# A change to a kernel

A Trainium2 kernel in Tile. Each change is traced through the code before it is run; then its result is given, and at the end why.

## The inputs

From the reference program:

~~~python
D_MODEL = 1024
BATCH = 1
SEQ = 512
DEPTH = 2
CHUNK = 64
N_MIXERS = 2
N_CONV_LAYERS = (DEPTH + 1) // 2
N_SSD_LAYERS = DEPTH // 2
N_MOD = 6
EPS = 1e-6
SC_WIDTH = 3
M_EXPAND = 2
M_D_INNER = M_EXPAND * D_MODEL
M_HEAD_DIM = 64
M_N_HEADS = M_D_INNER // M_HEAD_DIM
M_N_GROUPS = 8
M_HEADS_PER_GROUP = M_N_HEADS // M_N_GROUPS
M_D_STATE = 128
M_CONV_WIDTH = 4
M_CONV_DIM = M_D_INNER + 2 * M_N_GROUPS * M_D_STATE
M_IN_DIM = M_D_INNER + M_CONV_DIM + M_N_HEADS
SSD_CHUNK = CHUNK
D_FF = -(-8 * D_MODEL // (3 * 256)) * 256
kernel_name = "hybrid_shortconv_ssd_streaming_trunk"
_drawn_inputs = setup_inputs
def setup_inputs(seed: int = 0) -> dict:
    key = jax.random.key(seed)
    ks = jax.random.split(key, 20)
    f32 = jnp.float32
    nrm = lambda k, shape, scale: jax.random.normal(k, shape, f32) * scale
    dt_init = jnp.exp(jax.random.uniform(ks[11], (N_SSD_LAYERS, M_N_HEADS), f32,
                                         np.log(1e-3), np.log(1e-1)))
    return {
        "x": nrm(ks[0], (BATCH, SEQ, D_MODEL), 1.0),
        "c": nrm(ks[1], (BATCH, D_MODEL), 1.0),
        "ada_w": nrm(ks[2], (D_MODEL, DEPTH * N_MOD * D_MODEL), 0.5 * D_MODEL ** -0.5),
        "ada_b": nrm(ks[3], (DEPTH * N_MOD * D_MODEL,), 0.02),
        "norm_g": 1.0 + nrm(ks[4], (DEPTH, 4, D_MODEL), 0.02),
        "a_w_in": nrm(ks[5], (N_CONV_LAYERS, D_MODEL, 3 * D_MODEL), D_MODEL ** -0.5),
        "a_conv_w": nrm(ks[6], (N_CONV_LAYERS, SC_WIDTH, D_MODEL), SC_WIDTH ** -0.5),
        "a_w_out": nrm(ks[7], (N_CONV_LAYERS, D_MODEL, D_MODEL), D_MODEL ** -0.5),
        "m_w_in": nrm(ks[8], (N_SSD_LAYERS, D_MODEL, M_IN_DIM), D_MODEL ** -0.5),
        "m_conv_w": nrm(ks[9], (N_SSD_LAYERS, M_CONV_WIDTH, M_CONV_DIM), M_CONV_WIDTH ** -0.5),
        "m_conv_b": nrm(ks[10], (N_SSD_LAYERS, M_CONV_DIM), 0.02),
        "m_dt_bias": dt_init + jnp.log(-jnp.expm1(-dt_init)),
        "m_a_log": jnp.log(jax.random.uniform(ks[12], (N_SSD_LAYERS, M_N_HEADS), f32, 1.0, 16.0)),
        "m_d": 1.0 + nrm(ks[13], (N_SSD_LAYERS, M_N_HEADS), 0.1),
        "m_norm_g": 1.0 + nrm(ks[14], (N_SSD_LAYERS, M_D_INNER), 0.02),
        "m_w_out": nrm(ks[15], (N_SSD_LAYERS, M_D_INNER, D_MODEL), M_D_INNER ** -0.5),
        "f_w_in": nrm(ks[16], (DEPTH, D_MODEL, 2 * D_FF), D_MODEL ** -0.5),
        "f_w_out": nrm(ks[17], (DEPTH, D_FF, D_MODEL), D_FF ** -0.5),
    }
def setup_inputs(seed=0):
    import zlib
    import numpy as np
    out = dict(_drawn_inputs(seed))
    spreads = {}
    factors = {'norm_g': 2.715, 'm_conv_b': 8.0, 'm_d': 28.264, 'm_norm_g': 42.831}
    for name, (base, spread) in spreads.items():
        noise = np.random.default_rng([zlib.crc32(name.encode()), seed]).standard_normal(out[name].shape)
        drawn = base * np.exp(spread * noise) if base else spread * noise
        out[name] = __import__('jax').numpy.asarray(drawn.astype(out[name].dtype))
    for name, factor in factors.items():
        out[name] = (out[name] * factor).astype(out[name].dtype)
    return out
~~~

## The kernel

This version passes the check below. Parts that the changes do not touch are left out, as marked.

~~~python
from contextlib import ExitStack
import concourse.bass as bass
import concourse.tile as tile
from concourse import mybir
from concourse.masks import make_identity, make_upper_triangular
from concourse._compat import with_exitstack
F32 = mybir.dt.float32
F32R = mybir.dt.float32r
AF = mybir.ActivationFunctionType
ALU = mybir.AluOpType
AX = mybir.AxisListType
PSUM = bass.MemoryType.PSUM
DRAM = bass.MemoryType.DRAM
P = 128
T = 512
D = 1024
KD = D // P
DFF = 2816
NF = DFF // P
# ... lines 20 to 30 left out
PRODUCTS = (("A", "b11", "a11"), ("B", "b21", "a12"), ("C", "b22", "a12"), ("D", "b12", "s1"),
            ("A", "b22", "a11"), ("A", "b11", "a21"), ("A", "b21", "a22"))
@with_exitstack
def trunk_kernel(
# ... lines 35 to 37 left out
    m_conv_b, m_dt_bias, m_a_log, m_d, m_norm_g, m_w_out, f_w_in, f_w_out,
    out,
):
# ... lines 41 to 148 left out
    def ada_first(j, i, staged, cpad):
# ... lines 150 to 168 left out
        sums = small(2)
        dve.tensor_reduce(sums, pa[:, 256:512].rearrange("p (b g r) -> p b g r", b=2, r=32)[:, :, :, 0],
                          axis=AX.X, op=ADD)
        dve.tensor_add(m2, sums, b2)
# ... lines 173 to 177 left out
    def load_w(srcs, nk=KD, k0=0, later=None):
        st = wst_p.tile([P, 8, 256], F32, tag="wst", name="wst")
        o = 0
        for m, c0, n in srcs:
            dma(st[:, :nk, o:o + n], m[k0 * P:(k0 + nk) * P, c0:c0 + n].rearrange("(k p) f -> p k f", p=P))
            o += n
        res = []
        for b in range(o // P):
            w = whl_p.tile([P, 2, 8, P], F32R, tag="whl", name="whl")
            sw = st[:, :nk, b * P:(b + 1) * P]
            if later is None:
                split_w(sw, w, nk)
            else:
                later.append((lambda sw=sw, w=w: act.copy(w[:, 0, :nk, :], sw),
                              lambda sw=sw, w=w: dve.tensor_tensor(w[:, 1, :nk, :], sw,
                                                                   w[:, 0, :nk, :].bitcast(F32), SUB)))
            res.append(w)
        return res
    def load_wo(m, hf, k0, nk, later=None, stage=None):
        src = m[k0 * P:(k0 + nk) * P, hf * T:(hf + 1) * T].rearrange("(k p) f -> p k f", p=P)
# ... lines 198 to 201 left out
        for k in range(0, nk, 2):
# ... lines 203 to 208 left out
            if later is None:
                split_w(sk, w, 2)
            else:
                later.append(lambda sk=sk, w=w: split_w(sk, w, 2))
            res += [(k0 + k, w, 0), (k0 + k + 1, w, 1)]
        return res
    def load_rows(m, hf, k0, nk, stage=None):
        src = m[k0 * P:(k0 + nk) * P, hf * T:(hf + 1) * T].rearrange("(k p) f -> p k f", p=P)
# ... lines 217 to 220 left out
        else:
            raws = [stage() for _ in range(0, nk, 2)]
            for k, raw in enumerate(raws):
                dma(raw, src[:, 2 * k:2 * k + 2, :])
        def split(k, raw):
            w = whl_p.tile([P, 2, 2, T], F32R, tag="whl", name="whlo")
            split_w(raw, w, 2)
            return [(k0 + k, w, 0), (k0 + k + 1, w, 1)]
        return [lambda k=k, raw=raw: split(2 * k, raw) for k, raw in enumerate(raws)]
    def load_lead(srcs, tile4, later=None):
# ... lines 231 to 239 left out
        for b in range(o // P):
            parts = [tile4([P, 2, 4, P], F32R, "whl4") for _ in range(2)]
            for i, w in enumerate(parts):
                def op(w=w, src=st[:, 4 * i:4 * i + 4, b * P:(b + 1) * P]):
                    split_w(src, w, 4)
                if later is None:
                    op()
                else:
                    later.append(op)
# ... lines 249 to 263 left out
    def in_chunk(w, h):
        pst = mm_ps("ip")
        mm_chunk(pst, w, h)
        return pst
# ... lines 268 to 315 left out
""".split()
    LATE = 3
    def out_begin(s, w, get_act, K, gg, xn_tile, first, lead, after, stage=None, ys=None, held=None, values=(),
# ... lines 319 to 322 left out
        def mm_tiles(hf, ks, tiles, get=get_act):
            for k, wt, kk in ks:
                a = get(k)
                for t in tiles:
                    tk = slice(t * P, (t + 1) * P)
                    pst = ys[hf][t]
                    for i, (al, wl) in enumerate(((0, 0), (0, 1), (1, 0))):
# ... lines 330 to 350 left out
        class Boundary:
            def __init__(self, tail):
                self.tail = tail
# ... lines 354 to 361 left out
            def m0(self, _, t):
                mm_tiles(0, self.tail[0], [t])
            def m1a(self, _, t):
                mm_tiles(1, self.tail[1][:2], [t])
            def m1b(self, _, t):
                mm_tiles(1, self.tail[1][2:], [t])
# ... lines 368 to 468 left out
        def finish(tail=None, ws=None, hooks=()):
            if tail == ():
                return mm_tiles
            bd = Boundary(tail or [load_wo(w, 0, K - 2, 2), load_wo(w, 1, K - 4, 4)])
# ... lines 473 to 497 left out
    class Units:
        FACTORS = {"P1": ("X", 0, "A"), "P2": ("X", 4, "B"), "P3": ("S", 0, "C"), "P4": ("Z", 4, "A"),
                   "P5": ("Y", 0, "C"), "P6": ("Y", 4, "A"), "P7": ("Z", 0, "A")}
        FIRST = ("P1", "P5", "P2")
        def __init__(self, w1, h, tq, sums_w, s_tile, raw_at, gates, raw_done, count):
            self.w1, self.h, self.tq, self.sums_w = w1, h, tq, sums_w
            self.s_tile, self.raw_at, self.gates, self.raw_done, self.count = s_tile, raw_at, gates, raw_done, count
            self.staged, self.wts, self.banks, self.outs = {}, {}, {}, {}
        def cols(self, u, f, kh=None):
            c0 = u % 2 * DFF + (4 + u // 2 * 2 + f) * P
            rows = slice(0, D) if kh is None else slice(kh * T, (kh + 1) * T)
            return self.w1[rows, c0:c0 + P].rearrange("(k p) f -> p k f", p=P)
# ... lines 510 to 549 left out
        def moving(self, q, k, hl):
# ... lines 551 to 554 left out
            i = ("P5", "P6", "P7", "P4").index(q)
            return self.tq[i // 2][:, i % 2, hl, k, :]
        def product(self, u, q):
            kind, k0, r = self.FACTORS[q]
            if q in self.FIRST:
                self.banks[r, u] = (aux_ps if r == "B" else mm_ps)(f"s{r}")
            dst, w = self.banks[r, u][:, HALVES[0]], self.wts[kind, u]
            for k in range(4):
                for i, (wl, al) in enumerate(((0, 0), (0, 1), (1, 0))):
                    pe.matmul(dst, w[:, wl, k0 + k, :], self.moving(q, k, al), skip_group_check=True,
                              start=q in self.FIRST and k == 0 and i == 0, stop=k == 3 and i == 2)
# ... lines 566 to 582 left out
        def c22(self, u):
            o, (lo, hi) = self.out_of(u, 1), HALVES
            dve.scalar_tensor_tensor(o[:, hi], self.banks["A", u][:, lo], -1.0, o[:, hi], MUL, SUB)
            if u % 2 == 0:
                act.activation(o[:, hi], o[:, hi], AF.Silu)
        def c21(self, u):
            o, f, lo = self.out_of(u, 1), 5 + u // 2 * 2, HALVES[0]
            act.activation(o[:, lo], self.banks["A", u][:, lo], AF.Copy if u % 2 else AF.Silu, scale=-1.0)
            if u % 2:
                dve.tensor_mul(o, o, self.gates[f])
                self.raw_done(f)
            else:
                self.gates[f] = o
    class Values:
# ... lines 597 to 615 left out
        def sums(self, b):
            va, vb, k, (lo, hi) = self.va, self.vb[b], self.half[b], HALVES
            dve.tensor_tensor(va[:, k, hi], vb[:, :, hi], va[:, k, hi], SUB)
            dve.tensor_add(vb[:, :, hi], vb[:, :, hi], va[:, k, lo])
# ... lines 620 to 638 left out
    with ExitStack() as ph:
        sums_p, first_p = ExitStack(), ExitStack()
        gx = ph.enter_context(tc.tile_pool(name="gx", bufs=1, side="right", reuse_waits="tile"))
        ada_p.append(sums_p.enter_context(tc.tile_pool(name="adap", bufs=3, side="right", reuse_waits="tile")))
# ... lines 643 to 664 left out
        def lead_load(kp, step=2):
            st = lead_src[kp] = wst_p.tile([P, 2, 768], F32, tag="wst", name="wst_l")
            for k in range(0, 2, step):
                yield
                for i, c0 in enumerate((D, 2 * D, 0)):
# ... lines 670 to 715 left out
        def ffn_lead(i, tile4):
            w1 = f_w_in[i]
            return [lambda later=None, c0=c0: load_lead([(w1, c0, 256)], tile4, later) for c0 in (0, DFF, 256)]
        def all_of(loads):
            return lambda: [w for load in loads for w in load()]
        def ffn_after(i):
            return lambda: load_w([(f_w_in[i], DFF + 256, 256)])
        with tc.manual_schedule(engines={PE_ENGINE, mybir.EngineType.SP, mybir.EngineType.Activation,
# ... lines 724 to 793 left out
            def step(name):
# ... lines 795 to 829 left out
                elif name[:2] == "k0" and name[2] in "abc":
# ... lines 831 to 865 left out
            splits, ws, acts, us, ggs = [], [], [], {}, []
            t0 = {}
            def load_pair(p):
                jp, kind = 2 + p // 3 * 2, (1, 2, 0)[p % 3]
                ws.extend(load_w([(w_in0, kind * D + jp * P, 256)], later=splits))
            def split(k):
                for op in splits[k]:
# ... lines 873 to 923 left out
            def w_prep(i):
                w = w_c[i] = whl_p.tile([P, 2, 2, T], F32R, tag="whl", name="whlo")
                for p in range(2):
                    src = b_(PRODUCTS[i][1], p)
                    act.copy(w[:, 0, p, :], src)
                    dve.tensor_tensor(w[:, 1, p, :], src, w[:, 0, p, :].bitcast(F32), SUB)
            def a_prep(i):
                a = a_c[i] = tile4([P, 2, 2, 256], F32R, "ao")
                for p in range(2):
                    src = a_(PRODUCTS[i][2], p)
                    act.copy(a[:, 0, p, :], src)
                    dve.tensor_tensor(a[:, 1, p, :], src, a[:, 0, p, :].bitcast(F32), SUB)
            def bank(r, t):
                return ys_c["ABCD".index(r) // 2][{"A": 2, "B": 0, "C": 0, "D": 2}[r] + t]
            def product(i):
                r = PRODUCTS[i][0]
                if bank(r, 0) is None:
                    hf, t = "ABCD".index(r) // 2, {"A": 2, "B": 0, "C": 0, "D": 2}[r]
                    ys_c[hf][t:t + 2] = [(aux_ps, mm_ps)[hf](f"y{hf}{t + q}") for q in range(2)]
                for sub in range(2):
                    tk = slice(sub * P, (sub + 1) * P)
                    for p in range(2):
                        for k, (al, wl) in enumerate(((0, 0), (0, 1), (1, 0))):
                            pe.matmul(bank(r, sub), a_c[i][:, al, p, tk], w_c[i][:, wl, p, :],
                                      start=i < 4 and p == 0 and k == 0, stop=False, skip_group_check=True)
# ... lines 949 to 958 left out
            def square_begin():
                w_prep(2)
# ... lines 961 to 963 left out
            early = {7: begin_sums, 8: lambda: row_sums("a21", "a11", "a21", SUB), 9: lambda: a_prep(1),
                     10: lambda: a_prep(3), 11: lambda: a_prep(0), 12: sums_end, 13: lambda: a_prep(2),
                     14: lambda: (a_prep(4), a_prep(5)), 15: lambda: (w_prep(1), a_prep(6)), 16: lambda: (square_begin(), row_split()), 17: lambda: w_prep(0)}
            for name in OPENING.split():
                step(name)
            for p in range(2):
                load_pair(p)
# ... lines 971 to 981 left out
            tiles = []
# ... lines 983 to 985 left out
            for k in range(18):
                i, jp = k % 6, 2 + k // 6 * 2
                if k % 2 == 0 and k < 14:
                    load_pair(k // 2 + 2)
# ... lines 990 to 994 left out
                elif k == 12:
                    for p in range(2):
                        add_(b_("b12", p), b_("b11", p))
                tiles.append(in_chunk(ws[k], h))
                if i == 0 and k:
                    lows.append(gate_b(jp - 1, tiles[k - 1]))
                elif i in (1, 2):
                    gate_c(jp + i - 1, tiles[k - 1])
                elif i in (3, 4):
                    gate_v(jp + i - 3, tiles[k - 1])
                    taps(jp + i - 3)
                elif i == 5:
                    lows.append(gate_b(jp, tiles[k - 1]))
# ... lines 1008 to 1030 left out
            product(1)
            w_prep(3)
            product(2)
# ... lines 1034 to 1038 left out
            lows.append(gate_b(KD - 1, tiles[17]))
# ... lines 1040 to 1042 left out
            for p in range(2):
                add_(b_("b21", p), b_("b22", p))
                pool.tensor_tensor(b_("b11", p), b_("b22", p), b_("b11", p), SUB)
            product(0)
# ... lines 1047 to 1050 left out
            product(3)
# ... lines 1052 to 1055 left out
            w_prep(5)
            ws0 = lead[0](todo[0])
            product(4)
            for t in range(2):
                dve.tensor_tensor(pd[:, t, :], pd[:, t, :], bank("A", t), SUB)
            plain(0, row45[:1], (0, 1))
            w_prep(6)
            product(5)
            tail = [load_wo(w_out0, 0, KD - 2, 2, todo[3], ada_tile)]
            ws0 += lead[1](todo[1])
            tail.append(load_wo(w_out0, 1, KD - 4, 4, todo[4], ada_tile))
            ws0 += lead[2](todo[2])
            for t in range(2):
                dve.tensor_add(bank("C", t), bank("C", t), pd[:, t, :])
            for t in range(2):
                act.activation(less[:, t, :], bank("A", t), AF.Copy, scale=-1.0)
            plain(0, row45[1:], (0, 1))
            for op in lows + todo[0]:
                op()
            product(6)
            for t in range(2):
                dve.tensor_add(bank("D", t), bank("D", t), less[:, t, :])
            plain(0, row45, (2, 3))
            for op in todo[3] + todo[4] + todo[1] + todo[2]:
                op()
            madds = ada_begin(3)
            put_off, quarters[:] = quarters[:], []
# ... lines 1083 to 1089 stand in the diff
        s_first = [ffp.tile([P, 2, 4, P], F32R, tag="ffx", name="wss")]
        tq = [ffp.tile([P, 2, 2, 4, 256], F32R, tag="ffa", name="tq0")]
        s_first.append(ffp.tile([P, 2, 4, P], F32R, tag="ffy", name="wss"))
        tq.insert(0, sa.tile([P, 2, 2, 4, 256], F32R, tag="wxa", name="tq1"))
        sums_w = sa.tile([P, 2, 2, 4, P], F32, tag="wxb", name="sg")
        raw1 = sa.tile([P, 4, T], F32, tag="raw1", name="raw1")
        raw3, raw2 = [sa.tile([P, 4, T], F32, tag=f"raw{q}", name=f"raw{q}") for q in (3, 2)]
        s1t = sa.tile([P, NS // 2, 256], F32, tag="s1t", name="s1t")
        raw = [sa.tile([P, 4, T], F32, tag="raw0", name="raw0"), raw1, raw2, raw3]
        wx, ff4 = [], []
        def s_tile(u):
            return s_first[u] if u < 2 else ffp.tile([P, 2, 4, P], F32R, tag="ff" + "xy"[u % 2], name="wss")
        def ff_tile(f):
            if f < NS + 4:
                if not ff4:
                    ff4.append(ffp.tile([P, 4, 2, T], F32R, tag="ffa", name="ff4"))
                return ff4[0][:, f - NS]
            return ffp.tile([P, 2, T], F32R, tag="ff" + "xy"[f % 2], name=f"ff{f}")
        lead_p = []
        def tile4l(shape, dtype, name):
            return lead_p[0].tile(shape, dtype, tag="b", name=name)
        xns = []
        def xn_lead():
            xn = xns.pop(0)
            return xn[:, 0, :], xn[:, 1, :]
        ssd_lead = [lambda later, srcs=srcs: load_lead([(wm_in, c0, n) for c0, n in srcs], tile4l, later)
                    for srcs in (((DIN, P), (DIN + P, P)), ((2 * DIN, P), (2 * DIN + D, P)), ((0, P), (P, P)))]
        h, lead_ps, rest, more = begun
        acts, ws, splits, gates, lows, todo, ggs = {}, list(more), [(), ()], {}, [], [], []
        w2 = f_w_out[0]
        ys, held, bank = [[None] * 4, [None] * 4], {}, {}
        def load_pair(p):
            ws.extend(load_w([(f_w_in[0], p % 2 * DFF + (4 + p // 2 * 2) * P, 256)], later=splits))
        def gate(f, pst):
            gates[f] = t2("g")
            act.activation(gates[f], pst, AF.Silu)
# ... lines 1126 to 1136 left out
        def up(f, pst):
            g = gates[f]
            if f < NS:
                dve.tensor_mul(raw[f // 4][:, f % 4, :], pst, g)
                raw_done(f)
                return
            a = acts[f] = ff_tile(f)
            dve.tensor_mul(g, pst, g)
            act.copy(a[:, 0, :], g)
            lows.append(lambda: dve.tensor_tensor(a[:, 1, :], g, a[:, 0, :].bitcast(F32), SUB))
        def low_parts(n=None):
            while lows and n != 0:
                lows.pop(0)()
                n = None if n is None else n - 1
# ... lines 1151 to 1156 left out
        def sums(n):
            for _ in range(n):
                have = len(fins)
                next(madds, None)
                if len(fins) > have:
                    todo.append(ada_end(have))
# ... lines 1163 to 1188 left out
        at = {item: q for q, item in enumerate(seq)}
# ... lines 1190 to 1193 left out
        def plain_load(hf, k0, src):
            dma(src, w2[k0 * P:(k0 + 2) * P, hf * T:(hf + 1) * T].rearrange("(k p) f -> p k f", p=P))
            return src
        def w_prep(item):
            w = w_of[item] = whl_p.tile([P, 2, 2, T], F32R, tag="whl", name="whlo")
            if item[0] == "p":
                split_w(plain[item[1:3]], w, 2)
                return
            (i, p), _ = tiles_s[item[1]]
            name = PRODUCTS[i][1]
            if p not in w4 and name[2] == "1":
                todo_w = [(slice(0, 2), wx[p // 2][:, :, int(name[1]) - 1, :])]
            else:
                todo_w = [(q, b_(name, p + q)) for q in range(2)]
            for sl, src in todo_w:
                act.copy(w[:, 0, sl, :], src)
                dve.tensor_tensor(w[:, 1, sl, :], src, w[:, 0, sl, :].bitcast(F32), SUB)
        def a_prep(item):
            if item[0] == "p":
                return
            a = a_of[item] = ao_p[0].tile([P, 2, 2, 256], F32R, tag="ao", name="ao")
            (i, p), _ = tiles_s[item[1]]
            src = a_(PRODUCTS[i][2], p, 2)
            act.copy(a[:, 0], src)
            dve.tensor_tensor(a[:, 1], src, a[:, 0].bitcast(F32), SUB)
            if i == 0:
                dve.tensor_tensor(a_("a11", p, 2), a_("s1", p, 2), a_("a11", p, 2), SUB)
            elif i == 1:
                dve.tensor_add(a_("a12", p, 2), a_("a12", p, 2), a_("a11", p, 2))
        def product(item):
            for sub in range(2):
                for q, (i, p) in enumerate(tiles_s[item[1]]):
                    r = PRODUCTS[i][0]
                    if (r, sub) not in bank:
                        bank[r, sub] = (aux_ps if r in "AB" else mm_ps)(f"c{r}")
                        hf, t = {"B": (0, 0), "A": (0, 2), "C": (1, 0), "D": (1, 2)}[r]
                        ys[hf][t + sub] = bank[r, sub]
                        first = True
                    else:
                        first = False
                    w, a, tk = w_of[item], a_of[item], slice(sub * P, (sub + 1) * P)
                    for k, (wl, al) in enumerate(((0, 0), (1, 0), (0, 1))):
                        pe.matmul(bank[r, sub], a[:, al, q, tk], w[:, wl, q, :], start=first and k == 0,
                                  stop=False, skip_group_check=True)
        def behind(q):
            for t in range(2):
# ... lines 1240 to 1247 left out
                elif q == at["s", 6 * per - 1]:
                    held[1, 2 + t] = c22[:, t, :]
                    act.activation(c22[:, t, :], bank["A", t], AF.Copy, scale=-1.0)
            for p in range(n_s):
# ... lines 1252 to 1255 left out
                if q == 9 + p:
                    dve.tensor_tensor(b_("b11", p), b_("b22", p), b_("b11", p), SUB)
        with tc.manual_schedule(engines={PE_ENGINE, mybir.EngineType.SP, mybir.EngineType.Activation,
                                         mybir.EngineType.DVE, mybir.EngineType.Pool}):
            part_of = Units(f_w_in[0], h, tq, sums_w, s_tile, lambda f: raw[f // 4][:, f % 4, :], gates,
                            raw_done, UN1)
# ... lines 1262 to 1266 left out
            part_of.fetch(0)
            rest(0)
            gate(0, lead_ps[0])
# ... lines 1270 to 1273 left out
            sums(2)
# ... lines 1275 to 1281 left out
            for b in range(2):
                vs.sums(b)
            gate(1, lead_ps[1])
            rest(3)
            for b, k in enumerate(vs.half):
                vs.hi(1, vs.vb[b][:, :, hi_], k, -1.0)
                vs.lo(1, vs.vb[b][:, :, hi_], k, -1.0)
            rest(4)
            gate(2, lead_ps[4])
            vs.hi(2, va[:, :, hi_])
            vs.lo(2, va[:, :, hi_])
            part_of.fetch(1)
            part_of.split_x(0)
            part_of.sum_y(0)
            rest(5)
            gate(3, lead_ps[5])
            acc = [in_chunk(more[0], h)]
            up(0, lead_ps[2])
            part_of.split_y(0)
            up(1, lead_ps[3])
            acc.append(in_chunk(more[1], h))
            part_of.sum_s(0)
            part_of.split_s(0)
            vs.fours()
            up(2, acc[0])
            values = []
# ... lines 1308 to 1321 stand in the diff
                    un.c12(v)
                else:
                    up(3, acc[1])
                un.low_x(u + 1)
                if u:
                    un.product(v, "P7")
                un.keep(u, "A", 0, lo_)
                un.product(u, "P5")
                if u:
                    un.c22(v)
                low_parts(1)
                un.product(u, "P2")
                un.keep(u, "C", 1, hi_)
                if u:
                    un.product(v, "P4")
# ... lines 1337 to 1343 stand in the diff
                    un.sum_y(u + 1)
                    un.sum_s(u + 1)
                un.product(u, "P6")
                if u:
                    un.c21(v)
# ... lines 1349 to 1355 stand in the diff
                un.keep(u, "A", 0, hi_)
                if not end:
# ... lines 1358 to 1397 stand in the diff
                if half == 0:
                    st = pair_st[k] = wst_p.tile([P, 8, 256], F32, tag="wst", name="wst")
                    for i in range(2):
                        w = ws[k + i] = whl_p.tile([P, 2, 8, P], F32R, tag="whl", name="whl")
                        src = st[:, :, i * P:(i + 1) * P]
                        splits[k + i] = (lambda w=w, src=src: act.copy(w[:, 0], src),
                                         lambda w=w, src=src: dve.tensor_tensor(w[:, 1], src,
                                                                                w[:, 0].bitcast(F32), SUB))
                c0 = (k - 2) // 2 % 2 * DFF + (4 + (k - 2) // 4 * 2) * P
                dma(pair_st[k][:, 4 * half:4 * half + 4, :],
                    f_w_in[0][half * T:(half + 1) * T, c0:c0 + 256].rearrange("(k p) f -> p k f", p=P))
            for k in range(k0, last + 1):
                if k - k % 2 + 4 <= last:
                    load_pair_at(k - k % 2 + 4, k % 2)
                if k < k0 + 6:
                    for i in (0, 2):
                        x_load((k - k0) % 3, i + (k - k0) // 3)
                if k in (last - 2, last - 1):
                    xy_load(n_s - 2 + k - last + 2)
                tiles[k] = in_chunk(ws[k], h)
                for step in todo:
                    next(step, None)
                q, j = divmod(k - 3, 4)
                if j < 2:
                    gate(4 + 2 * q + j, tiles[k - 1])
                else:
                    up(2 + 2 * q + j, tiles[k - 1])
                for op in splits.get(k + 2, ()):
                    op()
                low_parts()
                sums({last - 3: 2, last - 1: 2, last: 0}.get(k, 1))
                if k == 2 * NF - 12:
                    ggs.append(make_gg(1, gg_tile))
                if k == last - 1:
# ... lines 1432 to 1437 left out
                    gotp = ph.enter_context(tc.tile_pool(name="gotp", bufs=1, side="right", reuse_waits="tile"))
                    c22 = gotp.tile([P, 2, T], F32, tag="c22", name="c22")
                if k >= last - 1:
                    w_prep(seq[k - last + 1])
                    a_prep(seq[k - last + 1])
            w_prep(seq[2])
            a_prep(seq[2])
            up(NF - 1, tiles[last])
# ... lines 1446 to 1449 left out
            for p in range(n_s):
                add_(b_("b12", p), b_("b11", p))
            w_prep(seq[3])
            low_parts()
            leads, lead_ops, tail_w = [], [], [[], []]
            tails = ((0, NF - 2), (1, NF - 4), (1, NF - 2))
            def tail_split(i):
                hf, k0 = tails[i]
                w = whl_p.tile([P, 2, 2, T], F32R, tag="whl", name="whlo")
                split_w(plain[hf, k0], w, 2)
                tail_w[hf] += [(k0 + kk, w, kk) for kk in range(2)]
            for q, item in enumerate(seq):
                if item[0] == "s":
                    product(item)
# ... lines 1464 to 1472 left out
                if q + 4 < len(seq):
                    w_prep(seq[q + 4])
                if q + 3 < len(seq):
                    a_prep(seq[q + 3])
                if q == 27:
# ... lines 1478 to 1482 left out
                    for xn, (hf, k0) in zip(xns, tails):
                        plain[hf, k0] = plain_load(hf, k0, xn)
# ... lines 1485 to 1521 left out
    with ExitStack() as ph:
# ... lines 1523 to 1605 left out
        class Group:
            def __init__(self, g):
# ... lines 1608 to 1611 left out
                self.later = []
            def split(self, i):
                for part in self.later[i]:
                    part()
            def weights(self, i):
                g, later = self.g, self.later
                if i == 0:
                    self.wx = load_w([(wm_in, DIN + g * 256, 256)], later=later)
                elif i == 1:
                    self.wbc = load_w([(wm_in, 2 * DIN + g * P, P), (wm_in, 2 * DIN + D + g * P, P)],
                                      later=later)
                else:
                    self.wz = load_w([(wm_in, g * 256, 256)], later=later)
# ... lines 1625 to 1632 left out
            def project_z(self, q, pst=None):
                if q == 0:
                    self.zs = [st1(f"zs{i}", 1) for i in range(2)]
                if pst is None:
                    pst = in_chunk(self.wz[q], h)
# ... lines 1638 to 1751 left out
            def sums(self):
                self.ssg = aux_ps("ssg")
                if self.g == NG - 1:
                    pe.matmul(self.ssg, ones, self.accg, start=True, stop=True)
                else:
                    for i in range(2):
                        pe.matmul(self.ssg, ones_r, self.sqs[:, i, :], start=i == 0, stop=i == 1)
# ... lines 1759 to 1775 left out
        def late_sums():
# ... lines 1777 to 1789 left out
            for i, q0 in enumerate(sets):
# ... lines 1791 to 1833 left out
        def w_rows():
# ... lines 1835 to 1837 left out
            for p in range(NPS):
                add_(b_("b12", p), b_("b11", p))
# ... lines 1840 to 1845 left out
        def w_prep(i):
            w = w_of[i] = whl_p.tile([P, 2, 2, T], F32R, tag="whl", name="whlo")
            for p in range(NPS):
                src = b_(PRODUCTS[i][1], p)
                act.copy(w[:, 0, p, :], src)
                dve.tensor_tensor(w[:, 1, p, :], src, w[:, 0, p, :].bitcast(F32), SUB)
        def a_prep(i, tile):
            a = a_of[i] = tile([P, 2, NPS, 256], F32R, "ao")
            for p in range(NPS):
                src = a_(PRODUCTS[i][2], p)
                act.copy(a[:, 0, p, :], src)
                dve.tensor_tensor(a[:, 1, p, :], src, a[:, 0, p, :].bitcast(F32), SUB)
        def ys_tile(shape, dtype, name):
            return ysp.tile(shape, dtype, tag="ys", name=name)
        def product(i):
            r = PRODUCTS[i][0]
            for sub in range(2):
                bank, tk = ys_out["ABCD".index(r) // 2][{"A": 2, "B": 0, "C": 0, "D": 2}[r] + sub], \
                    slice(sub * P, (sub + 1) * P)
                for p in range(NPS):
                    for k, (al, wl) in enumerate(((0, 0), (0, 1), (1, 0))):
                        pe.matmul(bank, a_of[i][:, al, p, tk], w_of[i][:, wl, p, :],
                                  start=i < 4 and p == 0 and k == 0, stop=False, skip_group_check=True)
        def out_bank(r, t):
            return ys_out["ABCD".index(r) // 2][{"A": 2, "B": 0, "C": 0, "D": 2}[r] + t]
        def sums(dst, x, y, op):
            for p in range(NPS):
                dve.tensor_tensor(a_(dst, p), a_(x, p), a_(y, p), op)
        with tc.manual_schedule(engines={PE_ENGINE, mybir.EngineType.Activation, mybir.EngineType.DVE}):
# ... lines 1875 to 1887 left out
            nxt.later[1][0]()
            next(dts)
            nxt.later[1][1]()
# ... lines 1891 to 1910 left out
            nxt.later[2][0]()
            next(convs[2])
            nxt.later[2][1]()
# ... lines 1914 to 1954 left out
            cur.sums()
            for g in range(1, NG - 1):
# ... lines 1957 to 1963 left out
                nxt.later[3][0]()
# ... lines 1965 to 1968 left out
                nxt.later[3][1]()
                nxt.weights(2)
                nxt.later[4][0]()
# ... lines 1972 to 1980 left out
                nxt.later[4][1]()
                nxt.later[5][0]()
# ... lines 1983 to 1990 left out
                if nn:
                    nn.weights(0)
                    nn.later[0][0]()
# ... lines 1994 to 1998 left out
                nxt.later[5][1]()
# ... lines 2000 to 2002 left out
                if nn:
                    nn.later[0][1]()
# ... lines 2005 to 2009 left out
                else:
                    ys_out[0] = [mm_ps(f"y0{t}") for t in range(2)]
                    w_prep(1)
                    a_prep(1, ys_tile)
                nxt.project_z(1)
                cur.sums()
# ... lines 2016 to 2021 left out
            def between():
                for op in ops[-4:]:
                    op()
                product(1)
# ... lines 2026 to 2048 left out
            sums("s1", "a21", "a22", SUB)
            rows_1 += load_rows(wm_out, 1, 4, 4)
            w_prep(3)
            a_prep(3, ys_tile)
            w_prep(0)
            cur.step_cc()
            next(parts[0])
            a_prep(0, ys_tile)
# ... lines 2057 to 2068 left out
            sums("a21", "a11", "a21", SUB)
            sums("a11", "s1", "a11", SUB)
            sums("a12", "a12", "a11", ADD)
            w_prep(2)
            a_prep(2, ys_tile)
# ... lines 2074 to 2076 left out
            product(3)
            cur.sums()
# ... lines 2079 to 2082 left out
            product(0)
            for op in next(parts[1]):
                op()
            w_prep(4)
            a_prep(4, ys_tile)
# ... lines 2088 to 2091 left out
            product(2)
# ... lines 2093 to 2098 left out
            product(4)
# ... lines 2100 to 2102 left out
            for p in range(NPS):
                dve.tensor_tensor(b_("b11", p), b_("b22", p), b_("b11", p), SUB)
            w_prep(5)
            a_prep(5, ys_tile)
# ... lines 2107 to 2109 left out
            product(5)
            w_prep(6)
            a_prep(6, ys_tile)
# ... lines 2113 to 2125 left out
            product(6)
            for t in range(2):
                dve.tensor_add(out_bank("D", t), out_bank("D", t), less[:, t, :])
            tail = [ends[0][0]()]
# ... lines 2130 to 2136 left out
            tail.append([w for part in ends[1] for w in part()])
            for op in todo[4:]:
                op()
            begun = parts[2](tail, leads)
    with ExitStack() as ph:
# ... lines 2142 to 2144 left out
        w1, w2 = f_w_in[1], f_w_out[1]
# ... lines 2146 to 2152 left out
        unit_of = {p: i for i, u in enumerate(units) for p in u}
# ... lines 2154 to 2156 left out
        def w2_tile(i):
            n = len(units[i])
            if i < 3:
                t = fb.tile([P, n, 2, D], F32, tag=f"w2t{i}", name=f"w2t{i}")
            else:
                t = wst_p.tile([P, 1, 2, D], F32, tag="wst", name="w2s")
            rows_of[i] = (t[:, :, 0, :], t[:, :, 1, :])
        def w2_load(i, *names):
            u = units[i]
            for name in names:
                r, c = int(name[1]) - 1, int(name[2]) - 1
                dma(b_(i, name), w2_rows(u[0], len(u))[:, :, r, c * T:(c + 1) * T])
# ... lines 2169 to 2171 left out
        def a_(name, p, n=1):
            if name == "s1":
                return s1t[:, p:p + n, :]
            c = int(name[2]) - 1
            v = raw[:, 2 * p:2 * (p + n), :].rearrange("p (i c) t -> p i c t", c=2)
            return v[:, :, c, slice(0, 256) if name[1] == "1" else slice(256, T)]
        def gate(f, pst):
            gates[f] = t2("g")
            act.activation(gates[f], pst, AF.Silu)
        pending = []
        def raw_done(f):
            if f % 4 == 3:
                p, n = f // 2 - 1, 2
            elif f == NF - 1:
                p, n = f // 2, 1
            else:
                return
            pending.append(lambda: dve.tensor_tensor(a_("s1", p, n), a_("a21", p, n), a_("a22", p, n), SUB))
            pending.append(lambda: dve.tensor_tensor(a_("a21", p, n), a_("a11", p, n), a_("a21", p, n), SUB))
        def s13(n=1):
            for op in pending[:n]:
                op()
            del pending[:n]
# ... lines 2195 to 2201 stand in the diff
        split_x, split_y, split_z, split_s = part_of.split_x, part_of.split_y, part_of.split_z, part_of.split_s
        sum_y, sum_s, wts = part_of.sum_y, part_of.sum_s, part_of.wts
        c11, c12, c21, c22 = part_of.c11, part_of.c12, part_of.c21, part_of.c22
        even = list(range(NP))
        odd = [4, 0, 1, 2, 3] + list(range(5, NP))
        turns = [odd if i in (1, 3) else even for i in range(7)]
        parts = []
        for run in ((0, 1, 2, 3, 4), (5,), (6,)):
            steps = [(i, p) for i in run for p in turns[i]]
            parts += [steps[k:k + 2] for k in range(0, len(steps), 2)]
        NT = len(parts)
        w_of, a_of = {}, {}
        def w_prep(n):
            w = whl_p.tile([P, 2, 2, T], F32R, tag="whl", name="whlo")
            part = parts[n]
            us = {unit_of[p] for _, p in part}
            if len(us) == 1 and len(part) == 2:
                todo = [(slice(0, 2), b_(us.pop(), PRODUCTS[part[0][0]][1]))]
            else:
                todo = [(slice(q, q + 1), b_(unit_of[p], PRODUCTS[i][1])[:, units[unit_of[p]].index(p):][:, :1])
                        for q, (i, p) in enumerate(part)]
            for sl, srcw in todo:
                act.copy(w[:, 0, sl, :], srcw)
                dve.tensor_tensor(w[:, 1, sl, :], srcw, w[:, 0, sl, :].bitcast(F32), SUB)
            w_of[n] = w
        def a_prep(n):
            a = fo.tile([P, 2, 2, 256], F32R, tag="ao", name="ao")
            part = parts[n]
            if len(part) == 2 and part[0][0] == part[1][0] and part[1][1] == part[0][1] + 1:
                todo = [(slice(0, 2), part[0], 2)]
            else:
                todo = [(slice(q, q + 1), st, 1) for q, st in enumerate(part)]
            for sl, (i, p), m in todo:
                srca = a_(PRODUCTS[i][2], p, m)
                act.copy(a[:, 0, sl, :], srca)
                dve.tensor_tensor(a[:, 1, sl, :], srca, a[:, 0, sl, :].bitcast(F32), SUB)
            for _, (i, p), m in todo:
                if i == 0:
                    dve.tensor_tensor(a_("a11", p, m), a_("s1", p, m), a_("a11", p, m), SUB)
                elif i == 1:
                    dve.tensor_add(a_("a12", p, m), a_("a12", p, m), a_("a11", p, m))
            a_of[n] = a
        bank = {}
        def products(tiles):
            for sub in range(2):
                for n in tiles:
                    for q, (i, p) in enumerate(parts[n]):
# ... lines 2249 to 2254 left out
                        for k, (hl, al) in enumerate(((0, 0), (1, 0), (0, 1))):
                            pe.matmul(bank[r][sub], a[:, al, q, tk], w[:, hl, q, :],
                                      start=first and k == 0, stop=last and k == 2, skip_group_check=True)
        with tc.manual_schedule(engines={PE_ENGINE, mybir.EngineType.SP, mybir.EngineType.Activation,
                                         mybir.EngineType.DVE, mybir.EngineType.Pool}):
            def t1(i):
                add_(b_(i, "b12"), b_(i, "b11"))
            def t3(p):
                i = unit_of[p]
                q = units[i].index(p)
                dve.tensor_tensor(b_(i, "b11", q), b_(i, "b22", q), b_(i, "b11", q), SUB)
# ... lines 2266 to 2275 left out
            gate(0, lead_ps[0])
# ... lines 2277 to 2287 left out
            for b, k in enumerate(vs.half):
                vs.sums(b)
                vs.hi(1, vb[b][:, :, HI], k, -1.0)
            gate(1, lead_ps[1])
            vs.hi(2, va[:, :, HI])
            rest(3)
            for b, k in enumerate(vs.half):
                vs.lo(1, vb[b][:, :, HI], k, -1.0)
            vs.lo(2, va[:, :, HI])
            fetch(1)
            rest(4)
            gate(2, lead_ps[4])
            split_x(0)
            sum_y(0)
            rest(5)
            gate(3, lead_ps[5])
            acc = in_chunk(more[0], h)
            up(0, lead_ps[2])
            split_y(0)
            up(1, lead_ps[3])
            acc2 = in_chunk(more[1], h)
            sum_s(0)
            split_s(0)
            up(2, acc)
            t_four(0)
            for u in range(UN):
                v = u - 1
                last = u == UN - 1
                if u + 2 <= UN:
# ... lines 2317 to 2323 stand in the diff
                    c12(v)
                else:
                    t_four(1)
                    up(3, acc2)
                part_of.low_x(u + 1)
                if u:
                    product(v, "P7")
                keep(u, "A", 0, LO)
                product(u, "P5")
                if u:
                    c22(v)
                    s13()
                product(u, "P2")
                keep(u, "C", 1, HI)
                if u:
                    product(v, "P4")
                c11(u)
                split_z(u)
                if not last:
                    sum_y(u + 1)
                    sum_s(u + 1)
                product(u, "P6")
                if u:
                    c21(v)
# ... lines 2348 to 2354 stand in the diff
                keep(u, "A", 0, HI)
                if not last:
                    split_s(u + 1)
            u = UN - 1
            w2_tile(0)
            w2_load(0, "b11", "b21")
# ... lines 2361 to 2395 stand in the diff
                rows_of[i] = (ht[2 * (i - 5)], ht[2 * (i - 5) + 1])
            late = range(5, len(units))
            for i in late:
                w2_load(i, "b11")
            w2_load(3, "b21")
            w2_load(4, "b21")
            for i in late:
                w2_load(i, "b21")
            for i in (1, 3, 4, *late):
                w2_load(i, "b22", "b12")
            for n in (2, 3):
                w_prep(n)
            a_prep(2)
            for i in (0, 2, 1, *range(3, len(units))):
                t1(i)
            st = [{"s2": small(2), "s1": small(1), "b1": small(1)} for _ in range(4)]
            spare = {n: rows_of[i][0][:, 0, T:] for n, i in
                     (("junk", 3), ("gg0", 5), ("gg1", 6), ("c22_0", 7), ("c22_1", 8))}
            gg = (spare["gg0"], spare["gg1"])
            got = {}
            def square(t, part, src):
                act.activation(spare["junk"], src, AF.Square, accum_out=st[t]["s2"][:, part:part + 1])
            def mean(t):
# ... lines 2419 to 2430 left out
            def behind(n):
# ... lines 2432 to 2465 left out
                for i, u in enumerate(units):
# ... lines 2467 to 2473 left out
            for n in range(NT - 3):
# ... lines 2475 to 2485 left out
                if n + 4 < NT:
                    w_prep(n + 4)
                if n + 3 < NT:
                    a_prep(n + 3)
# ... lines 2490 to 2507 left out
_INS = ['x', 'c', 'ada_w', 'ada_b', 'norm_g', 'a_w_in', 'a_conv_w', 'a_w_out', 'm_w_in', 'm_conv_w',
        'm_conv_b', 'm_dt_bias', 'm_a_log', 'm_d', 'm_norm_g', 'm_w_out', 'f_w_in', 'f_w_out']
_OUTS = [((1, 512, 1024), 'float32')]
def kernel(**inputs):
# ... lines 2512 to 2522 left out
    for i, (shape, dtype) in enumerate(_OUTS):
# ... lines 2524 to 2530 left out
~~~

## The check

Each version is built for the chip and then run in the instruction-level simulator with its race detector on. The run must end, and the outputs must be finite and agree with the reference within bounds. A version can fail by a data race, a semaphore race, a deadlock, NaN or inf, wrong values, a read of memory that it has not written, or a refusal by the build. The simulator fills memory that was never written with NaN and refuses most reads of bytes that still belong to an earlier tile. Tile gives a tile its slot at its first write; tiles of one tag take their slots in the order in which the code first writes them, while other ready work may be reordered; a deadlock over slots is found when the kernel is built.

## Change 1, to the kernel above

~~~diff
--- before.py
+++ after.py
@@ -1083,7 +1083,7 @@
             begun = parts[2](tail, ws0, {"lo0_7": (madds, madds), "lo1_3": (madds,)})
             quarters[:] = put_off
         first_p.close()
-        UN1 = 12
+        UN1 = 13
         ffp = ph.enter_context(tc.tile_pool(name="ffp", bufs=1, reuse_waits="tile"))
         st_p = ExitStack()
         sa = st_p.enter_context(tc.tile_pool(name="sa", bufs=1, reuse_waits="tile"))
@@ -1308,14 +1308,14 @@
             finish = out_begin(1, w2, lambda k: acts[k], NF, ggs, xn_lead, "aux", None,
                                lambda: None, ys=ys, held=held, values=values)[2]
             plain_tiles = finish(())
-            un, fu, pp = part_of, 4 + UN1, UN1 + 2
+            un, fu, pp = part_of, 3 + UN1, UN1 + 1
             for u in range(UN1):
                 v = u - 1
                 end = u == UN1 - 1
                 if not end:
                     un.fetch(u + 2)
                 else:
-                    more_n = load_w([(f_w_in[0], (fu + 1) * P, P), (f_w_in[0], DFF + fu * P, P)], later=splits)
+                    more_n = load_w([(f_w_in[0], DFF + (fu + 1) * P, P)], later=splits)
                 un.product(u, "P1")
                 un.high_x(u + 1)
                 if u:
@@ -1337,7 +1337,7 @@
                 un.c11(u)
                 for step in todo:
                     next(step, None)
-                if u and u % 2 == 0:
+                if u and (u % 2 == 0 or u > 6):
                     sums(1)
                 un.split_z(u)
                 if not end:
@@ -1349,7 +1349,6 @@
                 if end:
                     for op in splits[2]:
                         op()
-                    more_n += load_w([(f_w_in[0], DFF + (fu + 1) * P, P)], later=splits)
                 else:
                     un.split_y(u + 1)
                 un.product(u, "P3")
@@ -1358,40 +1357,30 @@
                     un.split_s(u + 1)
             u = UN1 - 1
             load_pair(pp)
+            load_pair(pp + 1)
             tiles = [in_chunk(un.wts["X", UN1], h)]
             un.c12(u)
+            sums(2)
+            un.product(u, "P7")
+            un.c22(u)
             for op in splits[3]:
                 op()
-            un.product(u, "P7")
-            gate(fu, tiles[0])
-            sums(2)
+            un.product(u, "P4")
+            up(fu, tiles[0])
+            un.c21(u)
             tiles.append(in_chunk(more_n[0], h))
-            un.c22(u)
+            low_parts(1)
             for op in splits[4]:
                 op()
-            un.product(u, "P4")
-            gate(fu + 1, tiles[1])
-            sums(2)
-            load_pair(pp + 1)
-            tiles.append(in_chunk(more_n[1], h))
-            un.c21(u)
-            for op in splits[5]:
-                op()
-            up(fu, tiles[2])
-            sums(2)
-            tiles.append(in_chunk(more_n[2], h))
-            for op in splits[6]:
-                op()
-            low_parts(1)
             sums(2)
             wx01 = sa.tile([P, 2, 2, 2, T], F32, tag="wxa", name="w2x")
             wx += [wx01[:, 0], wx01[:, 1], sa.tile([P, 2, 2, T], F32, tag="wxb", name="w2x")]
             low_parts()
-            tiles = {2 + 2 * UN1 + 3: tiles[3]}
+            k0 = 4 + 2 * UN1
+            tiles = {k0 - 1: tiles[1]}
             last = 2 * NF - 7
-            k0 = 2 + 2 * UN1 + 4
             ws = {k0 + i: w for i, w in enumerate(ws[2:])}
-            splits = {k0 + i: op for i, op in enumerate(splits[5:])}
+            splits = {k0 + i: op for i, op in enumerate(splits[3:])}
             todo_w, todo_s = [], []
             pair_st = {}
             def load_pair_at(k, half):
@@ -2195,7 +2184,7 @@
         def up(f, pst):
             dve.tensor_mul(raw[:, f, :], pst, gates[f])
             raw_done(f)
-        UN = 16
+        UN = 17
         part_of = Units(w1, h, tq, sums_w, lambda u: fo.tile([P, 2, 4, P], F32R, tag="ao", name="wss"),
                         lambda f: raw[:, f, :], gates, raw_done, UN)
         fetch, product, keep = part_of.fetch, part_of.product, part_of.keep
@@ -2317,7 +2306,7 @@
                     fetch(u + 2)
                 elif last:
                     tail = []
-                    n12 = load_w([(w1, 21 * P, P), (w1, DFF + 20 * P, P)], later=tail)
+                    n12 = load_w([(w1, DFF + 21 * P, P)], later=tail)
                 product(u, "P1")
                 part_of.high_x(u + 1)
                 if u:
@@ -2348,7 +2337,6 @@
                 if last:
                     for op in tail[0]:
                         op()
-                    n3 = load_w([(w1, DFF + 21 * P, P)], later=tail)
                 else:
                     split_y(u + 1)
                 product(u, "P3")
@@ -2361,35 +2349,27 @@
             w2_tile(2)
             w2_load(2, "b11", "b21", "b22", "b12")
             w2_load(0, "b22", "b12")
+            w2_tile(3)
+            w2_load(3, "b11")
             tiles = [in_chunk(wts["X", UN], h)]
             c12(u)
-            for op in tail[1]:
-                op()
             product(u, "P7")
-            gate(20, tiles[0])
-            tiles.append(in_chunk(n12[0], h))
+            up(20, tiles[0])
             c22(u)
-            for op in tail[2]:
-                op()
+            a_prep(0)
+            w_prep(0)
             product(u, "P4")
-            gate(21, tiles[1])
             w2_tile(1)
             w2_load(1, "b11")
-            w2_tile(3)
-            w2_load(3, "b11")
-            tiles.append(in_chunk(n12[1], h))
-            c21(u)
-            a_prep(0)
-            w_prep(0)
-            tiles.append(in_chunk(n3[0], h))
-            s13(2)
-            up(20, tiles[2])
             w2_tile(4)
             w2_load(4, "b11")
             w2_load(1, "b21")
+            tiles.append(in_chunk(n12[0], h))
+            c21(u)
             a_prep(1)
             w_prep(1)
-            up(21, tiles[3])
+            s13(2)
+            up(21, tiles[1])
             s13(2)
             ht = [hp.tile([P, 1, D], F32, tag=f"h{j}", name=f"w2h{j}") for j in range(KD)]
             for i in range(5, len(units)):
~~~

### Trace

1. The hunks in order.
- `UN1` goes 12→13: the unit count of the first feed-forward.
- `fu, pp` become `3 + UN1, UN1 + 1`. The last unit's `more_n` loads one block instead of two (tag "wst", later "whl").
- `sums(1)` gains the condition `or u > 6`.
- The second `more_n` load at the end of the unit is removed.
- The tail is rewritten: two `load_pair` together, products P7 and P4, `up(fu, …)`, one `in_chunk(more_n[0])`, and new `k0`, `tiles` and `splits` offsets.
- `UN` goes 16→17. `n12` becomes one block and `n3` goes.
- The last tail is reordered: `w2_tile(3)`, `up(20)`, and `a_prep(0)`/`w_prep(0)` before P4.

2. Which columns does unit 12 cover? `c0 = u % 2 * DFF + (4 + u // 2 * 2 + f) * P`. Unit 0 is gates 4, 5; unit 1 is ups 4, 5; unit 11 is ups 14, 15; unit 12 is gates 16, 17. `fu` = 3+13 = 16. The leftover tile `un.wts["X", UN1]` is unit 13 with f=0, as the old code used X of unit 12 as gate 16. That is column DFF+16·P, an up block. The new line `up(fu, tiles[0])` uses it as up 16. `more_n` loads DFF+17·P, up 17. Both match.

3. Do the loop's indices still fit? Old `k0` = 2+24+4 = 30; new `k0` = 4+26 = 30. `tiles = {29: tiles[1]}`. At k=30, `divmod(27, 4)` is (6, 3), so `up(2+12+3)` = `up(17, tiles[29])`, which is the up 17 block. At k=31, (7, 0) gives `gate(18, tiles[30])`. `pp` = 14, so `load_pair(14)` is gates 18, 19 and `load_pair(15)` is ups 18, 19, which are `ws[2:6]`, hence `ws[30..33]`. At k=30 the next load is 34. `last` stays 37.

4. Is each split run once and before its use? `splits` begins with two empty tuples. Index 2 is `more_n[0]`, 3 and 4 the pair 14, 5 and 6 the pair 15. Index 2 runs at the end of the last unit, 3 and 4 in the tail, and `splits[3:]` maps 30→3, 31→4, 32→5, 33→6. The loop runs `splits.get(k + 2)`, so k=30 runs 5 and k=31 runs 6. Entries 3 and 4 are not repeated. `in_chunk(ws[30])` follows splits[3]. Closed.

5. Gate values: who writes gates[16] and gates[17]? c12 and the output helper are left out. `c21` shows `self.gates[f] = o` for even u, with f = 5+12 = 17. It precedes k=30, which reads gates[17]. `c12(u)` precedes `up(16)`, and c22/c21 own row 1 only, so row 0 is complete after c12. An even unit's `o` cannot be the raw slot, since an odd unit multiplies `o` by `gates[f]` and then reports raw, so raw[4] should not be indexed. The exact line is left out.

6. Does `up(16)` overwrite moving data? `ff_tile(16)` takes tag "ffa", held by the tile inserted behind in `tq`. With `tq.insert(0, …)`, index 1 is the "ffa" tile, read by P7 and P4 per `moving`. In the new tail `un.product(u, "P4")` stands before `up(fu, tiles[0])`, so every reader is issued before the first write to the reused slot. The writer waits on PE, and PE's P4 waits on nothing later. "wxa" and "wxb" are retaken after all products. Its low part reads `g` by the full `low_parts()` before the loop, before `gate(18)` takes a fresh "g".

7. Accumulation in bank A: c22 needs A after P7, and c21 needs A after P4. The tail's order is P7, c22, P4, `up`, c21. The last block's order is P7, `up(20)`, c22, `a_prep(0)`, `w_prep(0)`, P4, …, c21. Both hold, and no P4 matmul is issued ahead of c22's read; Tile serializes the pair on one bank. The Trainium skill's PSUM page says a matmul without `first_mm` adds where bits are set; A's bits were set by P1 with `start`, and no other `start` enters that bank, since `in_chunk` takes its own tile.

8. Slots in PSUM for the tail: unit 12 holds A and C, tiles[0] one more "mm" bank, freed by `up(16)` before the next `in_chunk`. In the loop two units' A and C live together, so the tail wants no more. Last block: `up(20)` frees tiles[0] before `in_chunk(n12[0])`.

9. Could "wst" or "whl" deadlock? At the two `load_pair` calls the one-block `more_n` stage is already read (splits[2] done), leaving two stages live. Earlier, the first stage kept a second block, a second stage stood, and pair 14 made three. For "whl", splits[3] now comes after P7, where formerly it preceded P7 with two blocks outstanding; the need is smaller. In the second block, before P4, there are the Z weights, n12[0] and w_of[0]; formerly, before P7, Z and two n12 blocks. Not larger.

10. The modulation count: formerly u = 2, 4, 6, 8, 10 gave 5 and the tail 8, total 13. Now u = 2, 4, 6, 7, 8, 9, 10, 11, 12 gives 9 and the tail 4, total 13. The generators just advance earlier, and `todo` is stepped after c11 in each unit as before. What an `ada_end` step touches is left out.

11. Second feed-forward: unit 16 is gates 20, 21; X of unit 17 is DFF+20·P, used as `up(20, tiles[0])`; `n12` is DFF+21·P, used as `up(21, tiles[1])` after c21 sets gates[21]. `tail[0]` is run in the last unit. `fetch(17)` runs at u=15 by `u + 2 <= UN`.

12. The pending sums: f = 3, 7, 11, 15 push two entries each near u = 0, 4, 8, 12, drained one per unit. `raw_done(19)` comes in c21(15) during u=16, after that unit's `s13()`. The tail's `s13(2)` clears those two; `up(21)` pushes p=10, n=1, and the last `s13(2)` clears them. `a_prep(0)` needs s1 for p = 0, 1: drained at u = 1, 2. None is lost.

13. Early `a_prep(0)`/`w_prep(0)`: `w2_load(0, "b11", "b21")` precedes them. Tag "ao" is shared with the unit's S tile, whose P3 is already issued in the loop. Parts[0] is p = 0, 1; the unit list is left out, but unit 0 is loaded first, and `w_prep(1)` still follows `w2_load(1, "b11")`. `w2_tile(1)` stays behind P4. The `ht` tiles come after `in_chunk(n12[0])`, the last reader of `h`.

14. Weighing: every index, split, count and order closes on printed lines. The remaining doubt is the parity of `fetch` and the output helper, and the slightly larger rounding from one more product unit in each layer. The riskiest new access is `up(16)`'s write into "ffa", closed by `un.product(u, "P4")` standing before it. The forecast is a pass.

Verdict before the run: it passes the check (chance of passing: 84 in 100).

### Result

The version passed the check. It also gave the right result on a Trainium2 chip.

## Why change 1 passed

A near version read memory that it had not written, or went out of bounds:

~~~text
RuntimeError: Attempt to read data for sbuf tensor s1t_9498 (id: 1020) accessed memory that's potentially conflicting with
  - whl4_8943 (line 1814, id: 940)
~~~

From that version to this one:

~~~diff
--- before.py
+++ after.py
@@ -2369,4 +2369,5 @@
             a_prep(1)
             w_prep(1)
+            s13(2)
             up(21, tiles[1])
             s13(2)
~~~

The place that could break is the count of deferred sums in the second feed-forward. `raw_done` appends two operations per completed group of rows; `s13(n)` runs the first `n` and deletes them. The loop calls `s13()` once per unit from u = 1.

By hand: f = 3 is pushed at u = 0, f = 7 in `c21(3)` during u = 4, f = 11 during u = 8, f = 15 during u = 12. Each pair is gone within the next two units. With `UN = 17`, f = 19 comes from `c21(15)` during u = 16, after that unit's `s13()`, so two operations enter the tail. `up(21)` satisfies `f == NF - 1` and adds two for p = 10. Four must run, and the tail has two `s13(2)` calls.

The near version lacked the call before `up(21)`. Its only `s13(2)` ran the p = 8 pair and left p = 10 pending, so that part of `s1t` was never written. The message fits: a read of `s1t` meets bytes of an older `whl4`. The reader is likely `a_prep` at i = 0, p = 10, through `a_("s1", p, m)`.

The rule comes from the code (pushes must equal drains before use) and the message. Before the change the same `s13(2)` stood before `up(20, tiles[2])`.

The trace in hindsight. Step 12 decided it: it counted two operations left by `raw_done(19)`, two more from `up(21)`, and matched them to the two `s13(2)` calls. The near run confirms that both are needed.

One slip in step 12: "needs s1 for p = 0, 1: drained at u = 1, 2". One operation at u = 1 writes s1 for both; u = 2 writes `a21`.

Step 9's "the need is smaller" for "whl" in the first tail is not shown. `P4` still reads the Z weights, so Z and two blocks stand before `P4` now, as Z and two blocks formerly stood before P7; the printed lines give only "not larger".

The other recounts hold: 13 sums before and after, k0 = 30, `last` = 37, splits 3 to 6, `fetch(17)` at u = 15. Steps 5, 8, 9, 10 and 13 rested partly on left-out lines; the pass settles the rounding doubt of step 14 for these inputs.

To carry over. When a unit is added to a loop that defers work to a queue drained a fixed number at a time, recount pushes and drains from the first trip through the tail, noting whether each push falls before or after that trip's drain.
